# A change to a kernel

A Trainium2 kernel in Tile. Each change is traced through the code before it is run; then its result is given, and at the end why.

## The inputs

From the reference program:

~~~python
D_MODEL = 1024
BATCH = 1
SEQ = 512
DEPTH = 1
CHUNK = 64
Q_BLOCK = 128
EPS = 1e-6
D_MIX = D_MODEL
M_HEADS = 4
M_WIDTH = D_MIX // 2
M_HEAD_DIM = M_WIDTH // M_HEADS
CONV_WIDTH = 4
A_HEADS = 4
A_WIDTH = D_MIX - M_WIDTH
A_HEAD_DIM = A_WIDTH // A_HEADS
A_QK_DIM = A_HEAD_DIM // 2
IN_SIZES = (2 * M_WIDTH, M_WIDTH, M_WIDTH, M_HEADS, M_HEADS, A_WIDTH, A_WIDTH, A_WIDTH)
IN_COLS = sum(IN_SIZES)
IN_SPLITS = tuple(int(s) for s in np.cumsum(IN_SIZES)[:-1])
N_GROUPS = 4
EXPERTS_PER_GROUP = 8
N_EXPERTS = N_GROUPS * EXPERTS_PER_GROUP
TOP_K = 2
D_EXPERT = D_MODEL // 2
MOE_BLOCK = 256
GRID_W = 64
CTX_LEN = 256
D_HYENA = 512
D_GLA = D_MODEL - D_HYENA
GLA_HEADS = 4
GLA_DK = D_GLA // 2
GLA_DV = D_GLA
GLA_HEAD_DK = GLA_DK // GLA_HEADS
GLA_HEAD_DV = GLA_DV // GLA_HEADS
GATE_RANK = 16
GATE_NORMALIZER = 16.0
GLA_CHUNK = 64
SHORT_CONV = 3
FILTER_EMB = 33
FILTER_BANDS = (FILTER_EMB - 1) // 2
FILTER_HIDDEN = 64
FAST_DECAY_PCT = 0.3
SLOW_DECAY_PCT = 1.5
def setup_inputs(seed=0):
    out = dict(first_inputs(seed))
    for name, value in second_inputs(seed + 1).items():
        if name != "x":
            out[name + "_2"] = value
    return out
def setup_inputs(seed=0):
    import zlib
    import numpy as np
    out = dict(_drawn_inputs(seed))
    spreads = {}
    factors = {'b_igate': 64.0,
     'conv_b': 4.113,
     'm_norm_w': 3.022,
     'q_norm_w': 5.212,
     'k_norm_w': 4.299,
     'lambda_q1': 4.993,
     'a_norm_w': 3.586,
     'norm2_w': 3.468,
     'b_group': 5.609,
     'b_expert': 4.018,
     'ctx_2': 5.178,
     'c_ctx_2': 6.718,
     'norm_mlp_2': 20.085,
     'conv_b_2': 20.797,
     'gk_w_fwd_2': 3.276,
     'gk_b_fwd_2': 8.0,
     'gk_w_bwd_2': 3.329,
     'gk_b_bwd_2': 8.0,
     'gla_norm_2': 54.879,
     'norm_mix_2': 2.826,
     'filt_b1_2': 8.0,
     'filt_b2_2': 4.702,
     'filt_b3_2': 4.83,
     'filt_freq_2': 8.0}
    for name, (base, spread) in spreads.items():
        noise = np.random.default_rng([zlib.crc32(name.encode()), seed]).standard_normal(out[name].shape)
        drawn = base * np.exp(spread * noise) if base else spread * noise
        out[name] = __import__('jax').numpy.asarray(drawn.astype(out[name].dtype))
    for name, factor in factors.items():
        out[name] = (out[name] * factor).astype(out[name].dtype)
    return out
~~~

## The kernel

This version passes the check below. Parts that the changes do not touch are left out, as marked.

~~~python
import contextlib
import math
import numpy as np
import concourse.bass as bass
import concourse.tile as tile
from concourse import mybir
from concourse.bass import ds
F32 = mybir.dt.float32
F32R = mybir.dt.float32r
BF = mybir.dt.bfloat16
I32 = mybir.dt.int32
AF = mybir.ActivationFunctionType
OP = mybir.AluOpType
# ... lines 14 to 16 left out
NST, DBL, MID, NMAX = 34, 4, 24, 15
# ... lines 18 to 58 left out
    for _ in range(3):
# ... lines 60 to 63 left out
def split_psum(g, hi, lo, ps, scale=None):
# ... lines 65 to 67 left out
        nc.vector.tensor_tensor(lo, ps, hi, op=OP.subtract)
    else:
        nc.scalar.activation(hi, ps, AF.Copy, scale=scale)
        nc.vector.scalar_tensor_tensor(lo, ps, scale, hi, op0=OP.mult, op1=OP.subtract)
# ... lines 72 to 75 left out
    pool, tag, bufs = pools[g.turn[kind] % len(pools)]
# ... lines 77 to 82 left out
def xtile(g, shape, name, dt=F32R):
    g.turn_x += 1
    return g.moe.tile(shape, dt, name=name, tag=f"xg{g.turn_x % 3}", bufs=1)
# ... lines 86 to 109 left out
    g.nc.tensor.matmul(ps, ah, bh, start=start, stop=False)
    g.nc.tensor.matmul(ps, al, bh, start=False, stop=False)
    g.nc.tensor.matmul(ps, ah, bl, start=False, stop=stop)
def dense_nat(g, xh, xl, w, c0, ncol, evac, nkt=8, kt0=0, ntt=4, tail=0, pre=None, to=None):
    acc = [g.ps.tile([128, 512], F32, name="acc", tag="acc", bufs=4) for _ in range(ntt)]
    def part(tt, c, hi, lo):
        ts = slice(tt * 128, tt * 128 + 128)
        for k in range(2):
            mm3(g, acc[tt][:, :ncol], xh[:, kt0 + c + k, ts], xl[:, kt0 + c + k, ts], hi[:, k, :ncol], lo[:, k, :ncol],
                c + k == 0, c + k == nkt - 1)
    end = nkt - 2 * int(tail) if tail else nkt
    for c in range(0, end, 2):
        hi, lo = wchunk(g, w, (kt0 + c) * 128, 2, c0, ncol, pre.pop(0) if pre else None)
        fill(g)
        for tt in range(ntt):
            part(tt, c, hi, lo)
            if c == nkt - 2:
                evac(tt, acc[tt][:, :ncol])
    if tail:
        last = [wchunk(g, w, (kt0 + c) * 128, 2, c0, ncol, to=to and [t[:, c - end:c - end + 2, :] for t in to])
                for c in range(end, nkt, 2)]
        for tt in range(ntt):
            for i, (hi, lo) in enumerate(last):
                part(tt, end + 2 * i, hi, lo)
            evac(tt, acc[tt][:, :ncol])
def dense_tr(g, xh, xl, w, c0, ntile, evac, nkt=8, M=128, N=512, first=False):
    acc = [g.ps.tile([128, 512], F32, name="acc", tag="acc", bufs=4) for _ in range(ntile)]
    def part(j, c, hi, lo, n):
        js = slice(j * M, j * M + M)
        for k in range(2):
            mm3(g, acc[j][:M, n], hi[:, k, js], lo[:, k, js], xh[:, c + k, n], xl[:, c + k, n], c + k == n.start == 0, c + k == nkt - 1)
    begin = 0
    if first:
        begin = 4
        hl = [wchunk(g, w, c * 128, 2, c0, ntile * M) for c in (0, 2)]
        for n in (slice(0, N // 2), slice(N // 2, N)):
            for c in (0, 2):
                for j in range(ntile):
                    part(j, c, *hl[c // 2], n)
    for c in range(begin, nkt, 2):
        hi, lo = wchunk(g, w, c * 128, 2, c0, ntile * M)
        fill(g)
        for j in range(ntile):
            part(j, c, hi, lo, slice(0, N))
            if c == nkt - 2:
                evac(j, acc[j][:M, :N])
# ... lines 156 to 178 left out
    for tt in range(4):
        g.nc.sync.dma_start(g.x[:, tt, :], src[tt * 128:tt * 128 + 128, :])
def mixer1(g, mp):
# ... lines 182 to 187 left out
    xT = [big(f"xT{i}", sl)[:, :2048].rearrange("p (a b) -> p a b", a=4) for i, sl in enumerate(("av", "o"))]
    pre = []
    for c in range(0, 8, 2):
        nc.sync.dma_start(xT[c // 4][:, c % 4:c % 4 + 2, :], A["l_xT"][:, c:c + 2, :])
        pre.append(wload(g, w_in, c * 128, 2, 2056, 512))
# ... lines 193 to 195 left out
    def front():
        for c in range(0, 8, 2):
            for kt in (c, c + 1):
                t, sc = xT[kt // 4][:, kt % 4, :], col(g, "norm1_w", kt)
                nc.scalar.activation(xh[:, kt, :], t, AF.Copy, scale=sc)
                nc.vector.scalar_tensor_tensor(xl[:, kt, :], t, sc, xh[:, kt, :], op0=OP.mult, op1=OP.subtract)
# ... lines 202 to 206 left out
        for tt in range(4):
# ... lines 208 to 216 left out
        for tt in range(4):
# ... lines 218 to 223 left out
    def nat(dst):
        def f(tt, ps):
            nc.scalar.activation(dst[:, tt, :], ps, AF.Copy, scale=g.r1[:, tt:tt + 1])
# ... lines 227 to 233 left out
    def step():
        next(side, None)
# ... lines 236 to 257 left out
    for d in range(2):
        c = slice(32 * d, 32 * d + 4)
        nc.vector.tensor_copy(ghi[:, :, c], graw[:, :, d, :])
        nc.vector.tensor_tensor(glo[:, :, c], graw[:, :, d, :], ghi[:, :, c], op=OP.subtract)
# ... lines 262 to 275 left out
    nc.sync.dma_start(g.Y[64 * NST:64 * (NST + NMAX), :].rearrange("(b p) c -> p b c", p=64),
                      zz[:, None, :].to_broadcast([64, NMAX, 1024]))
    mq4, mk4 = (big(n)[:, :2064].rearrange("p (a b) -> p a b", a=4) for n in ("mq", "mk"))
    mq, mk = mq4[:, :, 4:516], mk4[:, :, 4:516]
    def conv(base, dst):
        nc.gpsimd.memset(dst[:, :, 0:4], 0.0)
        def f(j, ps):
# ... lines 283 to 286 left out
            nc.scalar.activation(cv, u[:, 1:513], AF.Identity, scale=col(g, "conv_w", ch), bias=col(g, "conv_b", ch))
# ... lines 288 to 290 left out
            nc.scalar.activation(th, cv, AF.Tanh, scale=0.5)
# ... lines 292 to 297 left out
    def evv(tt, ps):
        nc.scalar.activation(v1[:, tt, :, 0:128], ps.rearrange("p (a b) -> p a b", a=4), AF.Copy, scale=r1[:, tt:tt + 1])
    dense_nat(g, xh, xl, w_in, 1024, 512, evv)
    mo = big("mo")[:, :2048].rearrange("p (a b) -> p a b", a=4)
    def evo(tt, ps):
        nr = g.r1h
        nc.scalar.activation(mo[:, tt, :], ps, AF.Tanh, scale=nr[:, tt:tt + 1])
# ... lines 305 to 311 left out
    for src, kt0, nm in ((o, 4, "a_norm_w"), (hm, 0, "m_norm_w")):
# ... lines 313 to 317 left out
        for h in range(4):
            pt = g.ps.tile([128, 512], F32, name="pt", tag="acc" if kt0 else "t", bufs=4)
            for tt in range(4):
                nc.tensor.transpose(pt[:, tt * 128:tt * 128 + 128], src[:, tt, h * 128:h * 128 + 128], g.identf)
            split_psum(g, yh[:, kt0 + h, :], yl[:, kt0 + h, :], pt, sc)
# ... lines 323 to 330 left out
        def add(tt, ps, dh=dh):
# ... lines 332 to 336 left out
def group_rms(g, mp, src, n, D, scale, tag, big):
# ... lines 338 to 342 left out
    r = rsqrt(g, mp, ss, n, scale, tag)
    v = src.rearrange("p a (b c) -> p (a b) c", c=D)
    nc.vector.tensor_tensor(v, v, r[:, :, None].to_broadcast([128, n, D]), op=OP.mult)
def attention(g, mp, aq, ak, av, o, big):
    nc, A = g.nc, g.A
    lv = mp.tile([128, 4, 64], F32, name="lv", tag="graw", bufs=1)
    nc.scalar.dma_start(lv.rearrange("p a b -> p (a b)"), A["l_lambda"].to_broadcast([128, 256]))
# ... lines 350 to 354 left out
    nc.vector.tensor_tensor(ld[:, 2:3], ld[:, 1:2], ld[:, 0:1], op=OP.subtract)
# ... lines 356 to 367 left out
    for h in range(4):
        hs = slice(h * 128, h * 128 + 128)
        pq = g.ps.tile([128, 512], F32, name="pq", tag="t", bufs=4)
        for tt in range(4):
            nc.tensor.transpose(pq[:, tt * 128:tt * 128 + 128], aq[:, tt, hs], g.identf)
        z = qz[:, h % 2]
        for c in range(2):
            cs = slice(c * 64, c * 64 + 64)
            nc.scalar.activation(z[cs, c, :], pq[cs, :], AF.Copy, scale=qw[cs, :])
        pk = g.ps.tile([128, 512], F32, name="pk", tag="t", bufs=4)
        for tt in range(4):
# ... lines 379 to 405 left out
def mlstm_gates(g, mp, pg, gb, rb):
# ... lines 407 to 415 left out
    nc.scalar.activation(sp, sp, AF.Exp, scale=-1.0)
    nc.scalar.activation(sp, sp, AF.Ln, bias=1.0)
    nc.vector.scalar_tensor_tensor(lf, lf, 0.0, sp, op0=OP.min, op1=OP.subtract)
    B = mp.tile([4, 512], F32, name="B", tag="r4", bufs=5)
    one = g.ones[0:4, 0:1].to_broadcast([4, 512])
    nc.vector.tensor_tensor_scan(B, one, lf, 0.0, op0=OP.mult, op1=OP.add)
    nc.vector.tensor_tensor(ig, ig, B, op=OP.subtract)
    M = lf
# ... lines 424 to 428 left out
    nc.vector.tensor_tensor(Ml, M, Mh, op=OP.subtract)
    pa = g.ps.tile([128, 512], F32, name="pa", tag="t", bufs=4)
    for tt in range(4):
        ts = slice(tt * 128, tt * 128 + 128)
        nc.tensor.transpose(pa[:, tt * 8:tt * 8 + 4], ig[:, ts], g.identf[0:4, 0:4])
        nc.tensor.transpose(pa[:, tt * 8 + 4:tt * 8 + 8], B[:, ts], g.identf[0:4, 0:4])
# ... lines 435 to 437 left out
    nc.scalar.activation(em, ac[:, :, 4:8], AF.Exp, scale=-1.0)
    return ac, em, Mh, Ml
def mlstm(g, mp, gates, mq, mk, v1, mo, hm, big):
    nc, A = g.nc, g.A
    ac, em, Mh, Ml = gates
    for h in range(4):
# ... lines 444 to 447 left out
        nc.vector.tensor_tensor(mdg.rearrange("p (a b) -> p a b", a=4), pm.rearrange("p (a b) -> p a b", a=4),
                                g.bigl[:, None, :].to_broadcast([128, 4, 128]), op=OP.add)
        pT = [mp.tile([128, 2, 512], F32, name=f"pT{i}", tag="p", bufs=4) for i in range(2)]
        for s in range(4):
            t0 = s * 128
            D = mp.tile([128, 512], F32, name="D", tag="cv", bufs=2)
            nc.scalar.activation(D[:, t0:t0 + 128], mdg[:, t0:t0 + 128], AF.Exp, scale=-1.0, bias=ac[:, s, h:h + 1])
            if s < 3:
                nc.scalar.activation(D[:, t0 + 128:], pm[:, t0 + 128:], AF.Exp, scale=-1.0, bias=ac[:, s, h:h + 1])
            pk = g.ps.tile([128, 512], F32, name="pkq", tag="t", bufs=4)
            nc.tensor.matmul(pk[:, t0:], mk[:, h, t0:t0 + 128], mq[:, h, t0:], start=True, stop=True)
            nc.vector.scalar_tensor_tensor(pT[s // 2][:, s % 2, t0:], pk[:, t0:], 0.25 * 128 ** -0.5, D[:, t0:], op0=OP.mult, op1=OP.mult)
        for tt in range(4):
# ... lines 461 to 469 left out
            nc.scalar.activation(hm[:, tt, hs], po[:, :128], AF.Copy, scale=dn[:, 1:2])
# ... lines 471 to 473 left out
def routing_setup(g):
    nc, A = g.nc, g.A
    p = g.moe
    g.wge = g.gap1.tile([128, 8, 36], F32, name="wge")
    nc.sync.dma_start(g.wge, A["l_wge"])
    nc.vector.tensor_tensor(g.wge, g.wge, col(g, "norm2_w", n=8)[:, :, None].to_broadcast([128, 8, 36]), op=OP.mult)
    g.bge = g.gap.tile([128, 36], F32, name="bge")
    nc.sync.dma_start(g.bge, A["l_bge"].to_broadcast([128, 36]))
    t = g.b2d.tile([128, 2, 1024], F32, name="s4r", tag="s4", bufs=1)
    g.n2row, g.h0 = t[:, 0, :], t[:, 1, :]
    g.G0 = g.gap.tile([128, 4, 256], F32R, name="G0")
    nc.sync.dma_start(g.n2row, A["norm2_w"].to_broadcast([128, 1024]))
    g.iota = p.tile([128, 256], F32, name="iota")
    nc.gpsimd.iota(g.iota, pattern=[[1, 256]], base=0, channel_multiplier=0, allow_small_or_imprecise_dtypes=True)
    g.jm = g.gap.tile([128, 8], F32, name="jm")
    nc.vector.tensor_scalar(g.jm, g.iota[:, 0:8], -16.0, None, op0=OP.add)
    g.before = g.gap.tile([128, 128], BF, name="before")
    nc.gpsimd.dma_start(g.before, A["c_before"])
    g.ones_b = g.gap.tile([128, 128], BF, name="ones_b")
    nc.vector.memset(g.ones_b, 1.0)
def routing_rows(g):
    nc, x, tp = g.nc, g.x, g.gap
    ss = tp.tile([128, 4], F32, name="ss2")
    r2 = tp.tile([128, 4], F32, name="r2")
    lg = tp.tile([128, 4, 36], F32, name="lg")
    hh = g.ahl.tile([128, 4, 1024], F32R, name="hh", tag="ahi", bufs=1)
    hl = g.ahl.tile([128, 4, 1024], F32R, name="hl", tag="alo", bufs=1)
    for tt in range(4):
        scr = g.gap1.tile([128, 1024], BF, name="scr2", tag="xT", bufs=3)
# ... lines 503 to 539 stand in the diff
    nc.vector.tensor_tensor(lg, lg, g.bge[:, None, :].to_broadcast([128, 4, 36]), op=OP.add)
    def new(shape, name, dt=F32):
        return tp.tile(shape, dt, name=name)
    def jm(n):
        return g.jm[:, None, 0:n].to_broadcast([128, 4, n])
    def bc(v, n):
        return v[:, :, None].to_broadcast([128, 4, n])
    V = nc.vector
    gl = lg[:, :, 0:4]
    gm = new([128, 4], "gm")
    V.tensor_reduce(gm, gl, axis=AX.X, op=OP.max)
    gd = new([128, 4, 4], "gd")
    V.tensor_tensor(gd, gl, bc(gm, 4), op=OP.subtract)
    gc = new([128, 4, 4], "gc")
    V.scalar_tensor_tensor(gc, gd, 0.0, jm(4), op0=OP.is_equal, op1=OP.mult)
    gi = new([128, 4], "gi")
# ... lines 556 to 559 left out
    V.tensor_tensor(es, lg[:, :, 4:36].rearrange("p a (b c) -> p a b c", b=4), go[:, :, :, None].to_broadcast([128, 4, 4, 8]), op=OP.mult)
# ... lines 561 to 564 left out
    V.tensor_tensor(ei, ei, bc(m1, 8), op=OP.subtract)
# ... lines 566 to 574 left out
    V.tensor_tensor(ei, ei, bc(m2, 8), op=OP.subtract)
    V.scalar_tensor_tensor(c8, ei, 0.0, jm(8), op0=OP.is_equal, op1=OP.mult)
    V.tensor_reduce(ik[:, 1], c8, axis=AX.X, op=OP.min)
    V.tensor_tensor(ohk[:, 1], jm(8), bc(ik[:, 1], 8), op=OP.is_equal)
    v1 = new([128, 2, 4], "v1e")
    V.tensor_scalar(v1, gi[:, None, :].to_broadcast([128, 2, 4]), 512.0, 16.0 * 512 + 16 * 64, op0=OP.mult, op1=OP.add)
    V.scalar_tensor_tensor(v1, ik, 64.0, v1, op0=OP.mult, op1=OP.add)
    oh = new([128, 2, 4, 32], "oh", BF)
    for k in range(2):
        V.tensor_tensor(oh[:, k].rearrange("p a (b c) -> p a b c", b=4), go[:, :, :, None].to_broadcast([128, 4, 4, 8]),
                        ohk[:, k][:, :, None, :].to_broadcast([128, 4, 4, 8]), op=OP.mult)
    both = new([128, 4, 32], "both", BF)
    V.tensor_tensor(both, oh[:, 0], oh[:, 1], op=OP.add)
    pc = g.ps.tile([128, 512], F32, name="pc", tag="t", bufs=4)
    for tt in range(4):
        for t2 in range(tt + 1):
            nc.tensor.matmul(pc[:, tt * 32:tt * 32 + 32], g.before if t2 == tt else g.ones_b, both[:, t2, :],
# ... lines 592 to 597 stand in the diff
    V.tensor_tensor(t0, ohf, pc[:, None, 0:128].to_broadcast([128, 2, 128]), op=OP.mult)
    V.tensor_reduce(rk, t0.rearrange("p k (a b) -> p k a b", b=32), axis=AX.X, op=OP.add)
    g.slot0 = p.tile([128, 2, 4], F32, name="slot0")
    V.tensor_scalar(g.slot0, rk, 63.5, 8192.0, op0=OP.is_ge, op1=OP.mult)
# ... lines 602 to 607 stand in the diff
    V.tensor_scalar(d[:, 0:DBL], cnt[:, 0:DBL], 0.0, None, op0=OP.mult)
    V.tensor_scalar(d[:, DBL:32], cnt[:, DBL:32], 64.5, None, op0=OP.is_ge)
    V.tensor_tensor_scan(cm, g.ones[:, 0:32], d, 0.0, op0=OP.mult, op1=OP.add)
    V.scalar_tensor_tensor(d, cm, 2.5, d, op0=OP.is_le, op1=OP.mult)
    V.tensor_scalar(cm, cm, 2.0, None, op0=OP.min)
    V.tensor_tensor(rank, g.iota[:, 0:32], cm, op=OP.subtract)
    V.tensor_scalar(pos, rank, MID - 0.5, cm[:, 31:32], op0=OP.is_ge, op1=OP.mult)
    V.tensor_tensor(pos, pos, rank, op=OP.add)
    V.scalar_tensor_tensor(rank, cm, MID - 1.0, pos, op0=OP.add, op1=OP.subtract)
    V.tensor_tensor(rank, rank, d, op=OP.mult)
    V.tensor_tensor(pos, pos, rank, op=OP.add)
    sc = new([128, 2, 32], "sc")
    V.tensor_scalar(rank, pos, -float(MID), 0.0, op0=OP.add, op1=OP.max)
    V.tensor_scalar(rank, rank, 2.0, 64.0, op0=OP.min, op1=OP.mult)
    V.scalar_tensor_tensor(sc[:, 0], pos, 64.0, rank, op0=OP.mult, op1=OP.add)
# ... lines 623 to 625 left out
    V.tensor_tensor(t1, oh8[:, None, :, :].to_broadcast([128, 2, 8, 32]), sc[:, :, None, :].to_broadcast([128, 2, 8, 32]), op=OP.mult)
# ... lines 627 to 633 left out
    le = g.yg.tile([1, 32, 32], F32, name="le", tag="G", bufs=1)
    V.tensor_tensor(le, pos[0:1, None, :].to_broadcast([1, 32, 32]), g.iota[0:1, 0:32, None].to_broadcast([1, 32, 32]), op=OP.is_equal)
    nc.gpsimd.tensor_tensor(le, le, g.iota[0:1, None, 0:32].to_broadcast([1, 32, 32]), op=OP.mult)
# ... lines 637 to 643 left out
    V.tensor_tensor(ov[:, 0], ov[:, 0], d, op=OP.subtract)
    V.tensor_scalar(ov[:, 0], ov[:, 0], 0.0, None, op0=OP.max)
    V.tensor_tensor_scan(ov[:, 1], g.ones[:, 0:32], ov[:, 0], 0.0, op0=OP.mult, op1=OP.add)
    V.tensor_tensor(ov[:, 2], ov[:, 1], ov[:, 0], op=OP.subtract)
    V.tensor_scalar(ov[:, 2], ov[:, 2], 64.0, 64.0 * NST, op0=OP.mult, op1=OP.add)
    V.tensor_tensor(ov[:, 2], ov[:, 2], sc[:, 0], op=OP.subtract)
    V.tensor_tensor(ov[:, 2], ov[:, 2], sc[:, 1], op=OP.subtract)
    t1 = t1[:, 0]
    v2 = new([128, 8], "v2")
    V.tensor_tensor(t1, oh8, ov[:, 2][:, None, :].to_broadcast([128, 8, 32]), op=OP.mult)
# ... lines 654 to 659 left out
    le = g.yg.tile([1, 16, 32], F32, name="le", tag="G", bufs=1)
    V.tensor_tensor(le, ov[0:1, 1][:, None, :].to_broadcast([1, 16, 32]), g.iota[0:1, 0:16, None].to_broadcast([1, 16, 32]), op=OP.is_le)
# ... lines 662 to 665 left out
    wt = tp.tile([128, 28], F32, name="wt", tag="t0", bufs=1)
# ... lines 667 to 676 left out
def onehots(g, pool, sl, n, G):
    nc = g.nc
    bufs = 1
    if G is None:
        G = g.yg.tile([128, 4, 256], F32R, name="G", tag="G", bufs=1)
    else:
        bufs = 2
    a = []
    for tt in range(5):
        if tt < 4:
            a.append(pool.tile([128, 256], F32, name="Ga", tag="t0" if bufs == 2 and tt % 2 else "Ga", bufs=1))
            nc.vector.tensor_scalar(a[tt][:, :n], g.iota[:, :n], sl[:, 0, tt:tt + 1], None, op0=OP.is_equal)
        if tt >= bufs - 1 and (k := tt + 1 - bufs) < 4:
            nc.vector.scalar_tensor_tensor(G[:, k, :n], g.iota[:, :n], sl[:, 1, k:k + 1], a[k][:, :n], op0=OP.is_equal, op1=OP.add)
    return G
def gather(g, pool, slot, b0, nblk, xg, G=None):
    nc = g.nc
    n = nblk * 64
    sl = pool.tile([128, 2, 4], F32, name="sl", tag="sl", bufs=2)
    nc.vector.tensor_scalar(sl, slot, float(-64 * b0), None, op0=OP.add)
    G = onehots(g, pool, sl, n, G)
    t = xtile(g, [128, 8, 256], "xg", F32)
    xg.append(t)
    yield
    for kt in range(8):
        ks = slice(kt * 128, kt * 128 + 128)
        pg = g.ps.tile([128, 512], F32, name="pgx", tag="t", bufs=4)
        for i, src in enumerate((g.hh, g.hl)):
            for tt in range(4):
                nc.tensor.matmul(pg[:, :n], src[:, tt, ks], G[:, tt, :n], start=i + tt == 0, stop=i == 1 and tt == 3)
        nc.scalar.activation(t[:, kt, :n], pg[:, :n], AF.Copy)
        yield
def expert_block(g, pool, x, e, store, queue=None):
# ... lines 710 to 712 left out
    def pair():
        p = g.ps.tile([128, 512], F32, name="acc", tag="acc", bufs=4)
        if n == 64:
            return p[0:64, :], p[64:128, :]
        return p, g.ps.tile([128, 512], F32, name="acc", tag="acc", bufs=4)
    def products(ps, lhs, c, first, last):
        raw = ring(g, "raw", [128, 2, 512], F32)
        nc.sync.dma_start(raw.rearrange("p a b -> p (a b)"), w[:, c, :])
        for i in range(2):
            nc.tensor.matmul(ps[i], lhs, raw[:, i, :], start=first, stop=last)
# ... lines 723 to 727 left out
    a, h = (pool.tile([128, 512], F32, name="gu", tag="gu", bufs=3)[0:n] for _ in range(2))
# ... lines 729 to 731 left out
    pt = g.ps.tile([128, 512], F32, name="pth", tag="t", bufs=4)
    for f in range(4):
        nc.tensor.transpose(pt[:, f * n:f * n + n], h[:, f * 128:f * 128 + 128], g.identf[:n, :n])
    hT = pool.tile([128, 4, 128], F32, name="hT", tag="hT", bufs=2)[:, :, 0:n]
    nc.scalar.activation(hT, pt[:, :4 * n].rearrange("p (a b) -> p a b", a=4), AF.Copy)
# ... lines 737 to 747 left out
def moe(g, pool, xg):
    nc, A = g.nc, g.A
    eng = mybir.EngineType.SP
    groups = [(b, min(4, MID - b), False) for b in range(0, MID, 4)] + [(MID, 4, True)] + [(b, min(4, NST - b), False) for b in range(MID + 4, NST, 4)]
    def rows(i):
        xg = []
        return gather(g, pool, g.slot1, *groups[i][:2], xg), xg
    place, last, side = 0, None, iter(())
    with g.tc.manual_schedule(engines={mybir.EngineType.PE}):
        for i, (b0, nb, double) in enumerate(groups):
            steps, nxt = rows(i + 1) if i + 1 < len(groups) else (iter(()), None)
            if i == 7:
                context_norm(g, pool)
            next(steps, None)
            for b in range(0, nb, 2 if double else 1):
                e = place
                if place >= DBL:
                    e = nc.values_load(g.eoi[0:1, 32 + place:33 + place], engines=[eng], min_val=0, max_val=31)
                place += 1
                r0, n = (b0 + b) * 64, 128 if double else 64
                block = expert_block(g, pool, xg[0][:, :, b * 64:b * 64 + n], e, g.Y[r0:r0 + n, :],
# ... lines 769 to 772 left out
                if place == 31:
                    for _ in side:
                        pass
                    side = context_hidden(g, pool)
                for which in ORDER:
                    if which == "u":
                        next(block)
                    elif which == "s":
                        next(side, None)
                    elif which == "g":
                        for _ in range(8 * (2 if double else 1) // nb):
                            next(steps, None)
                    elif last:
                        next(last)
                last = block
            xg = nxt
        for _ in last:
            pass
        for _ in side:
            pass
# ... lines 793 to 797 left out
    with g.tc.For_i(0, n) as i:
        xg = []
        for _ in gather(g, pool, slt, 0, 1, xg):
            pass
        e = nc.values_load(g.eoi[0:1, ds(i, 1)], engines=[eng], min_val=0, max_val=31)
        for _ in expert_block(g, pool, xg[0][:, :, 0:64], e, g.Y[ds(i * 64 + 64 * NST, 64), :]):
            pass
# ... lines 805 to 807 left out
def combine(g, pool):
# ... lines 809 to 812 left out
    for tt in range(4):
# ... lines 814 to 816 left out
    with g.tc.manual_schedule(engines={mybir.EngineType.DVE}):
        for tt in range(4):
# ... lines 819 to 821 left out
        for tt in range(4):
            x, y = g.x[:, tt, :], yk[tt // 2][:, tt % 2]
            nc.vector.scalar_tensor_tensor(y[:, 0, :], x, 1.0, x, op0=OP.mult, op1=OP.mult, accum_out=ss[:, tt:tt + 1])
        r = rsqrt(g, pool, ss, 4, 1.0 / 1024, "hl")
        for t in range(2):
            row = pool.tile([128, 2, 1024], F32, name="xn", tag=("s1", "s2")[t], bufs=1)
            for i in range(2):
# ... lines 829 to 831 left out
                else:
                    nc.scalar.activation(row[:, i, :], x, AF.Copy, scale=sc)
                rows.append(row[:, i, :])
# ... lines 835 to 838 left out
def mod_setup(g):
# ... lines 840 to 842 left out
    nc.scalar.activation(g.sc2, cc, AF.Tanh, scale=0.5)
# ... lines 844 to 846 left out
def ada(g, pool, cbs, nctx, tag, ptag="acc"):
    nc, A = g.nc, g.A
    w = A["w_ada_2"][0]
    def end(cb, vs, acc):
        pm = g.ps.tile([128, 512], F32, name="pmod", tag=ptag, bufs=4)
        for v in vs:
            for j in range(4):
                nc.tensor.matmul(pm[:, v * 4 + j:v * 4 + j + 1], acc[v][:, j * 128:j * 128 + 128], g.ones[:, 0:1], start=True, stop=True)
# ... lines 855 to 857 left out
    for cb in cbs:
        vs = (0, 1) if cb < nctx else (0,)
        for c in range(4):
            raw = ring(g, "raw", [128, 2, 512], F32)
            nc.sync.dma_start(raw, w[c * 256:c * 256 + 256, cb * 512:cb * 512 + 512].rearrange("(a p) c -> p a c", p=128))
            if c == 0:
                if last:
                    end(*last)
                acc = [pool.tile([128, 512], F32, name="adac", tag=f"{tag}{v}", bufs=1) for v in vs]
            for k in range(2):
                kt = c * 2 + k
                for v in vs[::-1]:
                    s = g.sc2[:, v * 8 + kt:v * 8 + kt + 1]
                    with g.tc.high_priority(-100):
                        if v == 1 and kt in (1, 3, 5):
                            t = acc[v] if kt == 0 else pool.tile([128, 512], F32, name="adat", tag="adat", bufs=1)
                            nc.scalar.activation(t, raw[:, k, :], AF.Copy, scale=s)
                            if kt:
                                nc.gpsimd.tensor_tensor(acc[v], acc[v], t, op=OP.add)
                        elif kt == 0:
                            nc.vector.tensor_scalar(acc[v], raw[:, k, :], s, None, op0=OP.mult)
                        else:
                            nc.vector.scalar_tensor_tensor(acc[v], raw[:, k, :], s, acc[v], op0=OP.mult, op1=OP.add)
            yield
        last = cb, vs, acc
    yield
    end(*last)
def fill(g):
    if g.side:
        next(g.side, None)
def fill_all(g):
    for _ in g.side or ():
        pass
# ... lines 891 to 893 left out
    nc.vector.tensor_scalar(a, ps, col(g, b, P=64), col(g, "filt_freq", P=64), op0=OP.add, op1=OP.mult)
# ... lines 895 to 918 left out
def spectrum(g, pool):
# ... lines 920 to 924 left out
    nc.sync.dma_start(dl, A["c_deltas"].to_broadcast([128, 512]))
# ... lines 926 to 941 left out
    nc.gpsimd.tensor_tensor(wr[:, 1], wr[:, 0], wr[:, 1], op=OP.subtract)
    nc.vector.tensor_copy(alt, sm[:, 6:7].to_broadcast([128, 2]))
    yield
    yield
    def place(name, dt=F32):
        return g.moe.tile([128, 2, 512], dt, name=name, tag="nr", bufs=g.nn)
    g.spec = g.tc.dram_tile([8, 128, 512], F32, name="spec")
    for d, table in enumerate(("c_fcos", "c_fsin")):
        hi, lo = (g.resid.tile([128, 4, 512], F32R, name="f" + n, tag="x" + i, bufs=1) for n, i in (("hi", "a"), ("lo", "b")))
        for i in range(2):
            eo, dec = (place("f" + n) for n in ("eo", "dec"))
            for r in range(2):
                nc.scalar.activation(dec[:, r], dl, AF.Exp, scale=nt[:, 2 * r + i:2 * r + i + 1])
# ... lines 955 to 962 left out
            for r in range(2):
                first = not (d or i or r)
                nc.scalar.activation(sq if first else dec[:, r], eo[:, r], AF.Square)
                if not first:
                    nc.gpsimd.tensor_tensor(sq, sq, dec[:, r], op=OP.add)
            if i == 0:
                m, t = mid[64:65, :], eo[0:1, 1]
                nc.scalar.activation(m, t, AF.Copy)
                nc.vector.tensor_tensor(mid[96:97, :], t, m, op=OP.subtract)
                nc.vector.memset(t, 0.0)
            yield
            for r, op in enumerate((OP.add, OP.subtract)):
# ... lines 975 to 977 left out
                nc.vector.tensor_tensor(lo[:, q], dec[:, r], hi[:, q], op=OP.subtract)
# ... lines 979 to 984 left out
        for r in range(2):
            t = place("fout")
            for k, j in enumerate((0, 1) if r == d else (2, 3)):
                acc = g.ps.tile([128, 512], F32, name="fac", tag="t", bufs=4)
                cs = slice(j * 128, j * 128 + 128)
                for i in range(2):
                    mm3(g, acc, thi[:, i, cs], tlo[:, i, cs], hi[:, 2 * i + r, :], lo[:, 2 * i + r, :], i == 0, i == 1 and r == 1)
                if r == 0:
                    nc.tensor.matmul(acc, altr, mid[rest, :], start=False, stop=True)
# ... lines 994 to 1019 left out
    for tt in range(nt):
# ... lines 1021 to 1035 left out
def hidden_T(g, pool, rows, hi, lo, sc, sh, tmp="w2", kts=range(8)):
    nc = g.nc
    n = len(rows) * 128
    for kt in kts:
        pt = g.ps.tile([128, 512], F32, name="pt", tag="t", bufs=4)
        for tt, x in enumerate(rows):
# ... lines 1042 to 1050 left out
def hidden_T2(g, pool, row, hi, lo, sc, sh, k):
    nc = g.nc
    pt = g.ps.tile([128, 2, 256], F32, name="pt", tag="t", bufs=4)
    t = pool.tile([128, 2, 256], F32, name="hTt", tag="w2", bufs=g.nw2)
    for i in range(2):
        for tt in range(2):
# ... lines 1057 to 1083 left out
    for tt in range(nt):
# ... lines 1085 to 1088 left out
    nc.scalar.activation(e, e, AF.Exp, scale=-1.0)
# ... lines 1090 to 1096 left out
    for tt in range(2):
# ... lines 1098 to 1115 left out
def context(g, pool):
# ... lines 1117 to 1120 left out
    lg = log_gates(g, 2, g.gk, gr, t[:, 0], e)
    for tt in range(2):
# ... lines 1123 to 1144 left out
    for tt in range(2):
# ... lines 1146 to 1149 left out
        for tt in range(2):
# ... lines 1151 to 1159 left out
def mixer2(g, pool):
# ... lines 1161 to 1168 left out
    with g.tc.issue_after(g.last):
# ... lines 1170 to 1177 left out
        lg = log_gates(g, 4, g.gk, gr, slot("lz", "3"), slot("le", "12"))
# ... lines 1179 to 1226 left out
        for i in range(4):
            pt = g.ps.tile([128, 512], F32, name="pt", tag="t", bufs=4)
# ... lines 1229 to 1248 left out
        for q, (tab, ev) in enumerate((("c_fcos", evp), ("c_fsin", evq))):
            thi, tlo = wchunk(g, A[tab], 0, 2, 0, 512)
            acc = [g.ps.tile([128, 512], F32, name="acc", tag=("acc", "t")[q], bufs=4) for _ in range(4)]
            for j in range(4):
                js = slice(j * 128, j * 128 + 128)
                more = j // 2 == q
                for i in range(2):
                    c = (0 if more else 2) + i
                    mm3(g, acc[j], thi[:, i, js], tlo[:, i, js], un[0][:, c, :], un[1][:, c, :], i == 0, i == 1 and not more)
                if more:
                    nc.tensor.matmul(acc[j], altr, mid, start=False, stop=True)
                ev(j, acc[j])
        og = slot("og", "1")
        def evog(tt, ps):
            th = pool.tile([128, 512], F32, name="hcv", tag="w2", bufs=g.nw2)
            nc.scalar.activation(th, ps, AF.Tanh, scale=0.5)
# ... lines 1265 to 1274 left out
        nc.vector.tensor_tensor(o3, o3, r[:, :, None].to_broadcast([128, 16, 128]), op=OP.mult)
        nc.vector.tensor_tensor(o, o, og, op=OP.mult)
        yg = [slot("ygh", "2", F32R), slot("ygl", "8", F32R)]
        for h in range(4):
            pt = g.ps.tile([128, 512], F32, name="pt", tag="t", bufs=4)
            for tt in range(4):
                nc.tensor.transpose(pt[:, tt * 128:tt * 128 + 128], o[:, tt, h * 128:h * 128 + 128], g.identf)
            split_psum(g, yg[0][:, h, :], yg[1][:, h, :], pt, col(g, "gla_norm"))
# ... lines 1283 to 1285 left out
        for tag, n, terms in (("acc", 258, ((0, "c_icos"), (6, "c_isin"))), ("t", 256, ((2, "c_icos"), (4, "c_isin")))):
            acc = [g.ps.tile([128, 512], F32, name="acc", tag=tag, bufs=4) for _ in range(4)]
            for kt0, tab in terms:
                thi, tlo = wchunk(g, A[tab], kt0 % 4 * 128, 2, 0, n)
                for j in range(4):
                    js = slice(j * 128, j * 128 + 128)
                    for i in range(2):
                        mm3(g, acc[j][:, :n], Zh[:, kt0 + i, js], Zl[:, kt0 + i, js], thi[:, i, :n], tlo[:, i, :n],
                            kt0 in (0, 2) and i == 0, kt0 >= 4 and i == 1)
            par.append(acc)
# ... lines 1296 to 1301 left out
        acc = [[g.ps.tile([128, 512], F32, name="acc", tag=tag, bufs=4) for _ in range(4)] for tag in ("acc", "t")]
        def part(half, tt, c, hl, y, base):
            ts = slice(tt * 128, tt * 128 + 128)
            for k in range(2):
                mm3(g, acc[half][tt], y[0][:, c + k, ts], y[1][:, c + k, ts], hl[0][:, k, :], hl[1][:, k, :],
                    base and c + k == 0, not base and c + k == 3)
        for half in range(2):
            for c in (0, 2):
                hl = wchunk(g, w_out, (4 + c) * 128, 2, half * 512, 512)
                for tt in range(4):
                    part(half, tt, c, hl, yg, True)
        yh = [slot("yhh", "4", F32R), slot("yhl", "5", F32R)]
        for j in range(4):
            X, y = Xs[:, j, :], ys[:, j, :]
            nc.vector.tensor_tensor(y[:, 0:256], X[:, 0:256], par[1][j][:, 0:256], op=OP.add)
            nc.vector.tensor_tensor(y[:, 511:256:-1], X[:, 1:256], par[1][j][:, 1:256], op=OP.subtract)
            nc.vector.tensor_copy(y[:, 256:257], X[:, 256:257])
            t = pool.tile([128, 512], F32, name="hcv", tag="w2", bufs=g.nw2)
            nc.scalar.activation(t, uT[:, j, :], AF.Copy, scale=col(g, "hyena_bias", j))
# ... lines 1321 to 1323 left out
            nc.vector.tensor_tensor(yh[1][:, j, :], t, yh[0][:, j, :], op=OP.subtract)
        mlp_in = MlpIn(g, pool)
        def add(half, tt):
            hs = slice(half * 512, half * 512 + 512)
            t = pool.tile([128, 512], F32, name="hcv", tag="w2", bufs=g.nw2)
            nc.vector.tensor_tensor(t, acc[half][tt], g1[:, hs], op=OP.mult)
# ... lines 1330 to 1333 left out
        for half in range(2):
            hl = [wchunk(g, w_out, c * 128, 2, half * 512, 512) for c in (0, 2)]
            for tt in range(4):
                for i in range(2):
                    part(half, tt, 2 * i, hl[i], yh, False)
                if half == 0:
                    for _ in add(half, tt):
                        pass
        with g.tc.manual_schedule(engines={mybir.EngineType.DVE}):
            mlp_in.finish([add(1, tt) for tt in range(4)])
class MlpIn:
# ... lines 1345 to 1355 left out
    def pair(self, p):
        g, v = self.g, self.v
        tt = 2 * p
# ... lines 1359 to 1361 left out
        g.nc.scalar.activation(row[:, 1, :], g.x[:, tt + 1, :], AF.Copy, scale=v[:, tt + 1, 3:4])
        hs = [h[:, :, p * 256:p * 256 + 256] for h in g.h3]
        return [hidden_T2(g, self.pool, row, *hs, self.cc, g.mod[:, 24:32], k) for k in range(0, 8, 2)]
    def finish(self, add):
        g = self.g
        g.h3 = [g.ahl.tile([128, 8, 512], F32R, name="h3" + n, tag="a" + n, bufs=1) for n in ("hi", "lo")]
        for t in add[0], add[0], add[1], add[1]:
            next(t)
        a = self.pair(0)
        for t in *a, add[2], add[2], add[3], a[0], add[3], a[0], a[1]:
            next(t)
        b = self.pair(1)
        for t in b[0], b[1], a[1], b[0], b[1], b[0], b[1]:
            next(t)
        for t in a[2], a[3], a[2], a[3], b[2], b[3], b[2], b[3], b[2], b[3]:
            next(t)
def gla(g, pool, slot, lg, qk, v):
    nc, A = g.nc, g.A
    lv = lg.rearrange("p t (h d e) -> p t h d e", h=4, d=2)
# ... lines 1381 to 1383 left out
    for h in range(4):
        for c in range(4):
            o = (h * 4 + c) * 2
            nc.tensor.matmul(pc[:, o:o + 2], lg[:, c, h * 128:h * 128 + 128], g.halves, start=True, stop=True)
    ec = pool.tile([128, 16, 2], F32, name="ec")
    nc.scalar.activation(ec, pc[:, :32].rearrange("p (a b) -> p a b", b=2), AF.Exp, scale=1.0 / 16)
# ... lines 1390 to 1401 left out
    for tt in range(4):
# ... lines 1403 to 1405 left out
        for sgn, src, dst in ((1.0, qk[:, tt, 0:256], qc), (-1.0, qk[:, tt, 256:512], kc)):
            ex = pool.tile([128, 2, 4, 64], F32, name="ex", tag="w2", bufs=g.nw2)
            nc.scalar.activation(ex, pe.rearrange("p (d h e) -> p d h e", d=2, h=4), AF.Exp, scale=sgn / 16)
            nc.vector.tensor_tensor(dst[:, tt, :].rearrange("p (h d e) -> p d h e", h=4, d=2), ex,
                                    src.rearrange("p (h e) -> p h e", h=4)[:, None, :, :].to_broadcast([128, 2, 4, 64]), op=OP.mult)
    for h in range(4):
        hs = slice(h * 128, h * 128 + 128)
        pq = g.ps.tile([128, 512], F32, name="pq", tag="t", bufs=4)
        for tt in range(4):
            nc.tensor.transpose(pq[:, tt * 128:tt * 128 + 128], qc[:, tt, hs], g.identf)
        nc.scalar.activation(qT[:, h, :], pq, AF.Copy)
        nc.vector.tensor_tensor(qi[:, h, :].rearrange("p (c t) -> p c t", c=4), pq.rearrange("p (c t) -> p c t", c=4),
                                em[:, 0, h * 4:h * 4 + 4, None].to_broadcast([128, 4, 128]), op=OP.mult)
        pk = g.ps.tile([128, 512], F32, name="pk", tag="t", bufs=4)
        for tt in range(4):
# ... lines 1421 to 1428 left out
        nc.vector.tensor_tensor(dsb, pd.rearrange("p (c e) -> p c e", c=4),
                                em[:, 1, h * 4:h * 4 + 4, None].to_broadcast([128, 4, 128]), op=OP.mult)
# ... lines 1431 to 1438 left out
        pa = [g.ps.tile([128, 4, 2, 64], F32, name="pat", tag="t", bufs=4) for _ in range(2)]
        for d in range(2):
            for c in range(4):
                for sh in range(2):
                    ss = slice(c * 128 + sh * 64, c * 128 + sh * 64 + 64)
                    t0, t1 = (0, 2) if sh == d else ((1, 2) if d == 0 else (0, 1))
                    nc.tensor.matmul(pa[d][sh * 64:sh * 64 + 64, c, t0:t1, :].rearrange("p a b -> p (a b)"),
                                     z[:, d, ss], qT[:, h, c * 128 + t0 * 64:c * 128 + t1 * 64], start=True, stop=True)
# ... lines 1447 to 1449 left out
        for sh, ps_ in enumerate((f, b)):
            nc.vector.tensor_copy(a4[ps_, :, sh, :], pa[1][ps_, :, sh, :])
            nc.scalar.activation(a4[ps_, :, 1 - sh, :], pa[sh][ps_, :, 1 - sh, :], AF.Copy)
            nc.vector.copy_predicated(a4[ps_, :, sh, :], less[ps_, None, sh * 64:sh * 64 + 64].to_broadcast([64, 4, 64]), pa[0][ps_, :, sh, :])
        nc.vector.tensor_tensor(at, at, dbl[:, None, :].to_broadcast([128, 4, 128]), op=OP.mult)
# ... lines 1455 to 1461 left out
def mlp(g, pool, done):
# ... lines 1463 to 1467 left out
    for fh in range(2):
        mh = pool.tile([128, 16, 512], F32R, name="mh", tag="mh", bufs=1)
        ml = pool.tile([128, 16, 512], F32R, name="ml", tag="ml", bufs=1)
        for fb in range(4):
            def ev(j, ps, fb=fb):
# ... lines 1473 to 1477 left out
                nc.vector.tensor_tensor(ml[:, f, :], t, mh[:, f, :], op=OP.subtract)
            dense_tr(g, hi, lo, w1, fh * 2048 + fb * 512, 4, ev, first=fh + fb == 0)
# ... lines 1480 to 1482 left out
        for half in range(2):
# ... lines 1484 to 1492 left out
            with g.tc.manual_schedule(engines={mybir.EngineType.DVE}) if last else contextlib.nullcontext():
                dense_nat(g, mh, ml, w2[fh * 2048:fh * 2048 + 2048, :], half * 512, 512, add, nkt=16, tail=4 * last, to=to)
def final(g, pool, out):
    nc, A = g.nc, g.A
    nf = pool.tile([128, 1024], F32, name="nf")
    nc.sync.dma_start(nf, A["norm_final_2"].rearrange("(o d) -> o d", o=1).to_broadcast([128, 1024]))
# ... lines 1499 to 1503 left out
    def put(half, tt):
# ... lines 1505 to 1507 left out
        else:
            nc.scalar.activation(x, x, AF.Copy, scale=r)
# ... lines 1510 to 1520 left out
def setup2(g):
# ... lines 1522 to 1533 left out
    nc.vector.tensor_tensor(g.wg2[1], wr, g.wg2[0], op=OP.subtract)
# ... lines 1535 to 1614 left out
def build(tc, A, out, dbg=None, stop=None):
# ... lines 1616 to 1620 left out
    with tc.tile_pool(name="ps", bufs=1, space=PSUM) as g.ps, tc.tile_pool(name="const", bufs=1, reuse_waits="tile") as g.const, \
            tc.tile_pool(name="resid", bufs=1, reuse_waits="tile") as g.resid, tc.tile_pool(name="wst", bufs=1, reuse_waits="tile") as g.wst, \
            tc.tile_pool(name="ahl", bufs=1, reuse_waits="tile") as g.ahl, \
            tc.tile_pool(name="b2c", bufs=1, reuse_waits="tile") as g.b2c, \
            contextlib.ExitStack() as stack:
        set_rings(g)
        setup(g)
        with tc.tile_pool(name="mx1", bufs=1, reuse_waits="tile") as mp:
            g.xs = tc.dram_tile([512, 1024], F32, name="xs")
            g.Y = tc.dram_tile([64 * (NST + NMAX), 1024], F32, name="ybuf")
            yh, yl = mixer1(g, mp)
        g.b2d = stack.enter_context(tc.tile_pool(name="b2d", bufs=1, reuse_waits="tile"))
        with tc.tile_pool(name="moe", bufs=1, reuse_waits="tile") as g.moe:
            gaps = [tc.tile_pool(name=n, bufs=1, side=d, reuse_waits="tile") for n, d in (("gap", "right"), ("gap1", "left"))]
            g.gap, g.gap1 = [p.__enter__() for p in gaps]
# ... lines 1636 to 1641 stand in the diff
                t = g.moe.tile([128, 2, 2, 512], F32, name="x2r", tag="xg2", bufs=1)
                g.once += [(14, t[:, i]) for i in range(2)]
# ... lines 1644 to 1649 stand in the diff
                g.rings["raw"] += [(g.resid, "x" + i, j) for i in "ab" for j in range(2)]
                with tc.tile_pool(name="mblk", bufs=1, reuse_waits="tile") as mb:
                    moe(g, mb, xg)
            set_rings(g)
        block2(g, out)
def kernel(**inputs):
    import concourse.bacc as _bacc
    from concourse.bass_utils import run_bass_kernel_spmd as _run
    nc = _bacc.Bacc("TRN2", target_bir_lowering=False, num_devices=1)
    arrays, args = {}, {}
    inputs = {n: np.asarray(a) for n, a in inputs.items()}
    for name, a in {**{n: inputs[n] for n in WHOLE}, **laid(inputs), **host_consts()}.items():
        a = np.ascontiguousarray(a)
        arrays[f"in_{name}"] = a
        args[name] = nc.dram_tensor(f"in_{name}", a.shape, mybir.dt.from_np(a.dtype), kind="ExternalInput").ap()
# ... lines 1665 to 1669 left out
~~~

## The check

Each version is built for the chip and then run in the instruction-level simulator with its race detector on. The run must end, and the outputs must be finite and agree with the reference within bounds. A version can fail by a data race, a semaphore race, a deadlock, NaN or inf, wrong values, a read of memory that it has not written, or a refusal by the build. The simulator fills memory that was never written with NaN and refuses most reads of bytes that still belong to an earlier tile. Tile gives a tile its slot at its first write; tiles of one tag take their slots in the order in which the code first writes them, while other ready work may be reordered; a deadlock over slots is found when the kernel is built.

## Change 1, to the kernel above

~~~diff
--- before.py
+++ after.py
@@ -503,37 +503,32 @@
         nc.scalar.activation(scr, x[:, tt, :], AF.Square, accum_out=ss[:, tt:tt + 1])
     def scales(t0, n):
         nc.vector.tensor_copy(r2[:, t0:t0 + n], rsqrt(g, tp, ss[:, t0:t0 + n], n, 1.0 / 1024, f"r2{n}"))
-    scales(0, 3)
-    h = [g.h0] + [g.gap1.tile([128, 1024], F32, name="h", tag="y", bufs=2) for _ in range(2)]
-    for t in range(3):
-        nc.vector.scalar_tensor_tensor(h[t], x[:, t, :], r2[:, t:t + 1], g.n2row, op0=OP.mult, op1=OP.mult)
-    pl = [g.ps.tile([128, 512], F32, name="pl", tag="acc", bufs=4) for _ in range(2)]
+    h2 = g.moe.tile([128, 2, 1024], F32, name="h2", tag="xg1", bufs=1)
+    h = [g.h0, g.gap1.tile([128, 1024], F32, name="h", tag="y", bufs=1), h2[:, 0], h2[:, 1]]
+    for t0, n in ((0, 3), (3, 1)):
+        scales(t0, n)
+        for t in range(t0, t0 + n):
+            nc.vector.scalar_tensor_tensor(h[t], x[:, t, :], r2[:, t:t + 1], g.n2row, op0=OP.mult, op1=OP.mult)
+    pl = g.ps.tile([128, 512], F32, name="pl", tag="acc", bufs=4)
     for tt in range(4):
-        if tt == 3:
-            scales(3, 1)
         for i in range(2):
             pt = g.ps.tile([128, 512], F32, name="pt", tag="t", bufs=4)
             for k in range(4):
                 c = (i * 4 + k) * 128
                 nc.tensor.transpose(pt[:, k * 128:k * 128 + 128], x[:, tt, c:c + 128], g.identf)
             xT = g.gap1.tile([128, 512], F32, name="xT", tag="xT", bufs=3)
-            if i and tt == 3:
-                nc.vector.tensor_copy(xT, pt)
-            else:
-                nc.scalar.activation(xT, pt, AF.Copy)
+            nc.scalar.activation(xT, pt, AF.Copy)
             for k in range(4):
-                nc.tensor.matmul(pl[tt // 3][:, tt * 36:tt * 36 + 36], xT[:, k * 128:k * 128 + 128], g.wge[:, i * 4 + k, :],
+                nc.tensor.matmul(pl[:, tt * 36:tt * 36 + 36], xT[:, k * 128:k * 128 + 128], g.wge[:, i * 4 + k, :],
                                  start=i == 0 and k == 0, stop=i == 1 and k == 3)
     for t in range(4):
-        if t == 3:
-            h.append(g.gap1.tile([128, 1024], F32, name="h", tag="y", bufs=2))
-            nc.scalar.activation(h[3], x[:, 3, :], AF.Copy, scale=r2[:, 3:4])
-            nc.gpsimd.tensor_tensor(h[3], h[3], g.n2row, op=OP.mult)
         nc.scalar.activation(hh[:, t, :], h[t], AF.Copy)
-        nc.gpsimd.tensor_tensor(hl[:, t, :], h[t], hh[:, t, :], op=OP.subtract)
-    for t0, n in ((0, 3), (3, 1)):
-        nc.vector.tensor_tensor(lg[:, t0:t0 + n], pl[t0 // 3][:, t0 * 36:(t0 + n) * 36].rearrange("p (a b) -> p a b", b=36),
-                                r2[:, t0:t0 + n, None].to_broadcast([128, n, 36]), op=OP.mult)
+    def lows(*ts):
+        for t in ts:
+            nc.vector.tensor_tensor(hl[:, t, :], h[t], hh[:, t, :], op=OP.subtract)
+    g.lows = lows
+    lows(0, 1)
+    nc.vector.tensor_tensor(lg, pl[:, 0:144].rearrange("p (a b) -> p a b", b=36), r2[:, :, None].to_broadcast([128, 4, 36]), op=OP.mult)
     g.hh, g.hl, g.lg = hh, hl, lg
 def routing(g, first):
     nc, tp, p, lg = g.nc, g.gap, g.moe, g.lg
@@ -592,6 +587,7 @@
                              start=t2 == 0, stop=t2 == tt)
     for tt in range(4):
         nc.tensor.matmul(pc[:, 128:160], g.ones_b, both[:, tt, :], start=tt == 0, stop=tt == 3)
+    g.lows(2)
     t0 = tp.tile([128, 2, 128], F32, name="t0", tag="t0", bufs=1)
     rk = new([128, 2, 4], "rk")
     ohf = oh.rearrange("p k a b -> p k (a b)")
@@ -602,6 +598,7 @@
     V.tensor_tensor(v1, v1, rk, op=OP.add)
     V.tensor_tensor(g.slot0, g.slot0, v1, op=OP.add)
     first()
+    g.lows(3)
     cnt = pc[:, 128:160]
     pd = new([128, 4, 32], "pd")
     d, cm, rank, pos = (pd[:, i] for i in range(4))
@@ -1636,6 +1633,8 @@
             setup2(g)
             routing_setup(g)
             add_w_out(g, yh, yl, 0)
+            order = tc.manual_schedule(engines={mybir.EngineType.DVE})
+            order.__enter__()
             routing_rows(g)
             gaps[1].__exit__(None, None, None)
             with tc.tile_pool(name="yg", bufs=1, reuse_waits="tile") as g.yg:
@@ -1644,6 +1643,7 @@
                 g.once += [(14, g.yg.tile([128, 2, 512], F32, name="yr", tag="y", bufs=2)) for _ in range(2)]
                 xg = []
                 routing(g, lambda: [0 for _ in gather(g, g.gap, g.slot0, 0, DBL, xg, G=g.G0)])
+                order.__exit__(None, None, None)
                 gaps[0].__exit__(None, None, None)
                 set_rings(g, [(g.moe, "m", g.nm, 0), (g.moe, "n", g.nn, 0)])
                 g.rings["raw"] += [(g.wst, n, g.nhl) for n in ("whi", "wlo")] * g.nhl
~~~

### Trace

1. Hunks, in order.
 - routing_rows: `h` becomes `g.h0`, one gap1 "y" tile, and the two halves of `h2`, a new tile in `g.moe`, tag "xg1". All four h products move to VectorE. The two `pl` tiles become one. All xT evacuations go to ScalarE. The subtractions into `hl` move from GpSimd to VectorE inside `lows(*ts)`. Only `lows(0, 1)` is called here.
 - routing, after the pc matmuls: `g.lows(2)`.
 - routing, after `first()`: `g.lows(3)`.
 - build: `manual_schedule` for DVE is entered before `routing_rows` and left after `routing`.

2. The h tiles. `h2` is [128, 2, 1024] fp32, 8192 bytes per partition. The xtile that shares its tag family is [128, 8, 256] fp32, also 8192 bytes, so the slot size does not grow. `scales(0, 3)` precedes h[0..2] and `scales(3, 1)` precedes h[3]; each r2 column is written before its read. The operands are SBUF fp32 on VectorE, with a [P, 1] scalar. This is legal.

3. Could `lows(2)` or `lows(3)` read a closed pool? gap1 is closed after `routing_rows`. h[0] lies in b2d and h[1] in gap1, and both are consumed by `lows(0, 1)` before the exit. h[2] and h[3] lie in `g.moe`, which is still open. The deferred reads of h are therefore of live tiles.

4. The merged `pl`. The columns run from tt*36 to tt*36+36, with the last trip at 108:144; 144 fp32 are 576 bytes of a 2048-byte bank. Each tt starts with `start=i == 0 and k == 0`. The Trainium skill's PSUM page says a first matmul clears the has_written bits of the whole bank in its quadrants, while the data stay. The tt groups run one after another: tt=0 has finished all 8 products before tt=1 clears, and nothing accumulates into tt=0's columns again. The lg multiply reads columns 0:144 once all four groups are written, as [128, 4, 36]. The shapes agree, and VectorE takes one PSUM tensor input. Nothing wrong here.

5. xT with ScalarE for all eight trips: bufs=3 in tag xT, each released by its four matmuls. The removed VectorE copy carried no wait that another access used. The removed GpSimd multiply for h[3] is replaced by a VectorE product of the same value.

6. Who writes `hl[:, t, :]`? The old text wrote all four t before `g.hh, g.hl, g.lg = hh, hl, lg`. The new text has three writers:
 - `lows(0, 1)` writes t = 0 and 1 inside routing_rows;
 - `g.lows(2)` writes t = 2 after the pc matmuls;
 - `g.lows(3)` writes t = 3, standing on the line after `first()`.

7. What does `first()` read? It is `lambda: [0 for _ in gather(g, g.gap, g.slot0, 0, DBL, xg, G=g.G0)]`. The list comprehension runs the generator to its end before `first()` returns, so every instruction of that gather is traced by then. DBL = 4 gives n = 256. In gather, `for i, src in enumerate((g.hh, g.hl)):` and `for tt in range(4):` give eight matmuls per kt:
 - kt=0: hh[:, 0..3, 0:128], then hl[:, 0..3, 0:128];
 - kt=3: the same at columns 384:512;
 - kt=7: the same at columns 896:1024.
 Each kt ends with `src[:, tt, ks]` where src is g.hl and tt is 3.

8. Is `hl[:, 3, :]` written by any line before these matmuls? `hl` is a fresh tile, `g.ahl.tile([128, 4, 1024], F32R, name="hl", tag="alo", bufs=1)`. It takes its slot at the first write, `lows(0, 1)`. The only writer of index 3 is `lows(3)`, which comes after `first()`. So the eight reads of hl[:, 3] precede the only write of that quarter.

9. Could scheduling rescue it? Dependencies are recorded as instructions are traced. A matmul traced before the write cannot depend on it; the write instead becomes a write after read, and `lows(3)` must wait for those matmuls. The manual DVE order fixes only VectorE, where the gather's onehots precede `lows(3)` as well. No line makes PE wait for `lows(3)`. The read therefore meets bytes that this tile has never written: leftovers of the earlier "alo" tile, or unwritten fill.

10. For contrast, `hl[:, 2]`: `g.lows(2)` is traced before `first()`, so the matmuls for tt = 2 get a true dependency. `hh` is complete for all t in routing_rows. Only tt = 3 of hl is exposed.

11. Does tag xg1 add a slot cycle? gather calls `xtile`, whose tag is `xg{g.turn_x % 3}` after an increment. The starting value of `turn_x` is in a line left out. If the first tile were xg1, its first write, `nc.scalar.activation(t[:, kt, :n]...)`, would need h2 released. That needs `lows(3)`, which waits for the reads of hl[:, 3] up to kt = 7. Those in turn need pgx banks ("t", bufs=4) evacuated into that same tile: a cycle found at build. If the first tile is xg0 or xg2, this cycle does not exist. `x2r` takes xg2 and h2 takes xg1, which fits a rotation beginning at xg0, but the printed lines do not settle it.

12. The remaining DVE order: the subtractions of `lows` wait for hh from ScalarE and h from VectorE, both issued earlier. `lg` waits on pl from PE, and PE needs x, identf, wge and ScalarE's xT copies. No cycle arises there.

13. Weighing: the read of hl[:, 3] before its write follows from printed lines on every schedule. The slot cycle rests on an unseen starting value. The forecast is that the first gather's matmuls are refused for reading a quarter of `hl` not yet written; a build deadlock is the second possibility.

Verdict before the run: it reads memory that it has not written, or goes out of bounds (chance of passing: 3 in 100).

### Result

The version read memory that it had not written, or went out of bounds.

~~~text
RuntimeError: Attempt to read data for sbuf tensor hl_2626 (id: 360) accessed memory that's potentially conflicting with
  - yl_2242 (line 311, 
~~~

## Trying a fix

Steps 8 and 9 found this: hl_2626 (id 360) is `hl`, read by the first gather, and yl_2242 (line 311) is likely the earlier "alo" tile. The message is cut after "line 311,". The repair traces `g.lows(3)` before `first()`.

~~~diff
--- before.py
+++ after.py
@@ -598,6 +598,6 @@
     V.tensor_tensor(v1, v1, rk, op=OP.add)
     V.tensor_tensor(g.slot0, g.slot0, v1, op=OP.add)
+    g.lows(3)
     first()
-    g.lows(3)
     cnt = pc[:, 128:160]
     pd = new([128, 4, 32], "pd")
~~~

All four quarters of `hl` are then written before the gather is traced, so its products wait for VectorE. The last read of `h2` also precedes the gather, which removes the possible cycle over tag "xg1" of step 11. `lows(3)` waits only for `h[3]` and `hh`, both issued earlier. The remaining risk is a fault in left-out lines under the manual VectorE order. Chance of passing: 87 in 100.

The patched version passed the check.

The run bears out the cause, and the patch cures it: the gather's reads of `hl[:, 3]` now depend on their writer; the patched version was not run on a chip. The "possible cycle" over "xg1" was already excluded, since the failing version had been built. Given up is the onehots' place ahead of `g.lows(3)` in VectorE's manual order. Beside `g.lows(2)`, also ahead of `first()`, the call would serve too.

## Why change 1 failed

Tile draws dependencies from accesses already traced, so a read traced ahead of its write gets no edge to it. Before the change, `routing_rows` wrote all four quarters of `hl` before it returned, which protected the gather.

A chip would be harmed too: by the code, no order puts the write first, so PE would multiply leftover bytes into the gathered rows as `hl`'s low part (not run).

The trace in hindsight. The forecast of the trace was right. Steps 7 to 9 decided it, and the message bears out step 9's branch of leftovers from an earlier tile. That this tile had the tag "alo" is likely, not shown, because its tag stands in a line left out.

Step 1 is wrong in one clause: the products for `h[0]` to `h[2]` were on VectorE before the change, and only that for `h[3]` moved there. The verdict did not rest on it.

Step 11 rested on the left-out start of `turn_x`. The failing version was built and ran as far as the bad read, so its build found no deadlock over slots. The patched version traces `lows(3)` ahead of the gather, so the last read of `h2` waits for none of the gather's matmuls, whatever that start is.

To carry over. When a tile's writes are split into deferred calls placed around a callback, expand the callback (a list comprehension drains a generator) and check that each slice is written in program order before the first instruction that reads it.
